# A change to a kernel

A Trainium2 kernel in raw Bass. Each change is traced through the code before it is run; then its result is given, and at the end why.

## The inputs

From the reference program:

~~~python
D_MODEL = 1024
BATCH = 1
SEQ = 1024
DEPTH = 1
DEC_BATCH = 8
DEC_SEQ = 8
PAST_LEN = 256
PAGE_SIZE = 128
CONV_WIDTH = D_MODEL // 2
SB_HEADS = 8
SB_HEAD_DIM = 64
SB_WIDTH = SB_HEADS * SB_HEAD_DIM
KSIZE = 3
D_FF = 2816
PLE_DIM = 256
Q_BLOCK = 128
EPS = 1e-6
SB_BIAS_INIT = -6.0
IN_SIZES = [CONV_WIDTH] * 3 + [SB_WIDTH] * 3 + [D_MODEL] * 2
N_IN = sum(IN_SIZES)
IN_SPLITS = np.cumsum(IN_SIZES)[:-1].tolist()
kernel_name = "gated_shortconv_stickbreaking_convffn_decode_step"
_drawn_inputs = setup_inputs
def setup_inputs(seed: int = 0) -> dict:
    key = jax.random.key(seed)
    ks = iter(jax.random.split(key, 40))
    f32 = jnp.float32
    n_pages = PAST_LEN // PAGE_SIZE
    n_used = DEC_BATCH * n_pages
    n_pool = n_used + n_used // 4
    def nrm(shape, scale=1.0):
        return jax.random.normal(next(ks), shape, f32) * scale
    def gain(shape):
        return 1.0 + 0.05 * jax.random.normal(next(ks), shape, f32)
    x_prompt = nrm((BATCH, SEQ, D_MODEL))
    x_sample = nrm((DEC_BATCH, DEC_SEQ, D_MODEL))
    cache_k = nrm((DEPTH, n_pool, PAGE_SIZE, SB_HEADS, SB_HEAD_DIM))
    cache_v = nrm((DEPTH, n_pool, PAGE_SIZE, SB_HEADS, SB_HEAD_DIM))
    state_conv = nrm((DEPTH, DEC_BATCH, KSIZE - 1, CONV_WIDTH))
    state_ffn_conv = nrm((DEPTH, DEC_BATCH, KSIZE - 1, 2 * D_FF))
    page_table = jax.random.permutation(next(ks), n_pool)[:n_used].reshape(DEC_BATCH, n_pages).astype(jnp.int32)
    p_prompt = nrm((DEPTH, BATCH, SEQ, PLE_DIM))
    p_sample = nrm((DEPTH, DEC_BATCH, DEC_SEQ, PLE_DIM))
    return {
        "x_prompt": x_prompt, "x_sample": x_sample,
        "cache_k": cache_k, "cache_v": cache_v,
        "state_conv": state_conv, "state_ffn_conv": state_ffn_conv,
        "page_table": page_table, "p_prompt": p_prompt, "p_sample": p_sample,
        "g_pre_mix": gain((DEPTH, D_MODEL)),
        "w_in": nrm((DEPTH, D_MODEL, N_IN), D_MODEL ** -0.5),
        "w_conv_a": nrm((DEPTH, KSIZE, CONV_WIDTH), KSIZE ** -0.5),
        "w_a": nrm((DEPTH, CONV_WIDTH, D_MODEL), CONV_WIDTH ** -0.5),
        "w_b": nrm((DEPTH, SB_WIDTH, D_MODEL), SB_WIDTH ** -0.5),
        "sb_bias": SB_BIAS_INIT + nrm((DEPTH, SB_HEADS), 0.1),
        "w_o": nrm((DEPTH, D_MODEL, D_MODEL), D_MODEL ** -0.5),
        "g_post_mix": gain((DEPTH, D_MODEL)),
        "g_pre_ffn": gain((DEPTH, D_MODEL)),
        "w_up": nrm((DEPTH, D_MODEL, 2 * D_FF), D_MODEL ** -0.5),
        "w_conv_f": nrm((DEPTH, KSIZE, 2 * D_FF), KSIZE ** -0.5),
        "b_conv_f": nrm((DEPTH, 2 * D_FF), 0.01),
        "w_down": nrm((DEPTH, D_FF, D_MODEL), D_FF ** -0.5),
        "g_post_ffn": gain((DEPTH, D_MODEL)),
        "w_ple": nrm((DEPTH, PLE_DIM, D_MODEL), PLE_DIM ** -0.5),
        "g_ple_gate": gain((DEPTH, D_MODEL)),
        "w_ple_gate": nrm((DEPTH, D_MODEL, D_MODEL), D_MODEL ** -0.5),
        "g_post_ple": gain((DEPTH, D_MODEL)),
    }
def setup_inputs(seed=0):
    import zlib
    import numpy as np
    out = dict(_drawn_inputs(seed))
    spreads = {}
    factors = {'sb_bias': 8.0, 'b_conv_f': 7.739, 'g_ple_gate': 5.719}
    for name, (base, spread) in spreads.items():
        noise = np.random.default_rng([zlib.crc32(name.encode()), seed]).standard_normal(out[name].shape)
        drawn = base * np.exp(spread * noise) if base else spread * noise
        out[name] = __import__('jax').numpy.asarray(drawn.astype(out[name].dtype))
    for name, factor in factors.items():
        out[name] = (out[name] * factor).astype(out[name].dtype)
    return out
~~~

## The kernel

This version passes the check below. Parts that the changes do not touch are left out, as marked.

~~~python
from contextlib import ExitStack, contextmanager
import concourse.bass as bass
from concourse import mybir
F32 = mybir.dt.float32
F32R = mybir.dt.float32r
I32 = mybir.dt.int32
ALU = mybir.AluOpType
ACT = mybir.ActivationFunctionType
ds = bass.ds
P = 128
D = 1024
KD = D // P
SEQ = 1024
NB, NT = 8, 8
NS = NB * NT
TOK = SEQ + NS
GROUPS = [(0, 384), (384, 384), (768, 320)]
NG = 3
BLK = SEQ // P
CW = 512
NC4 = CW // P
# ... lines 22 to 24 left out
PAGES = 2
EPS = 1e-6
SCALE = 64 ** -0.5
BIG = 1.0e30
FAR = -BIG / SCALE
# ... lines 30 to 54 stand in the diff
    for units in ([3] * 40 + [6] * 8 + [3] * 8 + [(27, 3)] + [3] * 3 + [3, 3, 12, 12, 3, 3] * 10 + [12] * 2
                  + [(6, 12), (3, 12)] + [3] * 8):
        gap, k = units if isinstance(units, tuple) else (0, units)
        n += gap + k
        ends.append(n)
    return ends
ENDS = job_ends()
LAST_UP = NC4 * 10 + 8 + 8 + 4 + 60 - 1
WIDE0, WIDE1 = ENDS[NC4 * 10 + 16] - 3, ENDS[LAST_UP + 2]
XHI1 = 2 * NC4 + KD * NG
XHI2 = XHI1 + KD * NG + NFF + 2 * NG
class Count:
    def __init__(self):
        self.base, self.turn = 0, None
    def at(self, d=0):
        v = self.base + d
        return v if self.turn is None else v + self.turn
    def step(self, k=1):
        self.base += k
        return self.at()
@contextmanager
def loop(eng, n, adds):
    with eng.Fori(0, n) as it:
        before = {c: c.base for c in adds}
        for c, per in adds.items():
            c.turn = it * per
        yield it
        for c, per in adds.items():
            assert c.base - before[c] == per, (list(adds.values()), [x.base - before[x] for x in adds])
            c.turn = None
    for c, per in adds.items():
        c.base = before[c] + n * per
def build(nc, inp, out, gate_spill):
    with ExitStack() as ctx:
        def sem(name):
            return ctx.enter_context(nc.semaphore(name))
        BASE = 16512
        TOP = 229368
        def at(name, shape, offset, dt=F32):
            size = 4
            for x in shape[1:]:
                size *= x
            assert BASE + offset + size <= TOP, (name, offset + size)
            return nc.alloc_sbuf_tensor_at(name, shape, dt, offset=BASE + offset)
# ... lines 99 to 101 left out
            def take(self, name, shape, dt=F32):
                size = 4
                for x in shape[1:]:
                    size *= x
                t = at(name, shape, self.p, dt)
                self.p += (size + 31) // 32 * 32
                assert self.p <= self.end, (name, self.p, self.end)
                return t
# ... lines 110 to 115 left out
        ch, cl, oh, ol = (a.take(n, [P, NC4, TOK], F32R) for n in ("ch", "cl", "oh", "ol"))
        y = at("y", [P, KD, TOK], R1)
        xn2 = at("xn2", [P, BLK, D], R1 + ACTS)
        a = Region(R1 + ACTS, R2)
        fh, fl = a.take("fh", [P, 2, TOK], F32R), a.take("fl", [P, 2, TOK], F32R)
        pn = at("pn", [P, BLK + 1, PLE], R2 - 9 * PLE * 4)
        ple = at("ple", [P, KD, TOK], R1 + ACTS)
        on = at("on", [P, 2, 3, D], R1 + ACTS)
        xn = at("xn", [P, BLK + 1, D], R2)
        cout = at("cout", [P, NC4, TOK], R2)
        oT = at("oT", [P, NC4, TOK], R2 + NC4 * TOK * 4)
# ... lines 127 to 134 left out
        ident = a.take("ident", [P, P])
# ... lines 136 to 139 left out
        farb = a.take("farb", [P, 2, P])
        fars = a.take("fars", [P, 384])
        bfars = a.take("bfars", [P, 384])
        gains = a.take("gains", [P, 6 * KD])
        bias = a.take("bias", [P, 8])
        bias2 = a.take("bias2", [P, 8])
        qbd = a.take("qbd", [P, NB, 2, NT])
# ... lines 147 to 153 left out
        xn2s = a.take("xn2s", [NS, D])
        trif, compf = a.take("trif", [P, P]), a.take("compf", [P, P])
        gnat = a.take("gnat", [6 * KD, P])
        brow = a.take("brow", [1, 8])
        a = Region(R2 + ACTS, R3)
        qh, kh = a.take("qh", [P, TOK], F32R), a.take("kh", [P, TOK], F32R)
        qf, kf = at("qf", [P, TOK], a.p), at("kf", [P, TOK], a.p + TOK * 4)
        ql, kl = a.take("ql", [P, TOK], F32R), a.take("kl", [P, TOK], F32R)
# ... lines 162 to 173 stand in the diff
        lh = [a2.take(f"lh{i}", [P, 512], F32R) for i in range(2)]
        aa = [a2.take(f"aa{i}", [P, 512]) for i in range(2)]
        cwr = a2.take("cwr", [2 * NB + 3, P])
        so = a2.take("so", [P, 18])
        sot = a2.take("sot", [2 * NB, 2, P])
        cwt = a2.take("cwt", [P, 19])
        pgt = a2.take("pgt", [1, NB * PAGES], I32)
        ks = a2.take("ks", [P, NS])
# ... lines 182 to 198 left out
        banks = [nc.alloc_psum_tensor(f"bank{i}", [P, 512], F32) for i in range(8)]
# ... lines 200 to 202 left out
        sb_ = banks[3:5]
        pb_ = banks[5:7]
        mb_ = banks[6:8]
        ob_ = banks[7]
# ... lines 207 to 218 left out
        so_out = sem("so_out")
# ... lines 220 to 230 left out
        a_m = sem("a_m")
        a_abs, a_exp, a_ln, a_lhi, a_a = (sem(n) for n in ("a_abs", "a_exp", "a_ln", "a_lhi", "a_a"))
# ... lines 233 to 235 left out
        a_xhi = sem("a_xhi")
# ... lines 237 to 245 left out
        d_qbd = sem("d_qbd")
        d_qk = sem("d_qk")
        d_z, d_sp, d_llo, d_sub = (sem(n) for n in ("d_z", "d_sp", "d_llo", "d_sub"))
        d_so = sem("d_so")
# ... lines 250 to 252 left out
        d_mrg = sem("d_mrg")
        d_cg = sem("d_cg")
        d_act = sem("d_act")
        d_e = sem("d_e")
        sp_held, pe_held = sem("sp_held"), sem("pe_held")
# ... lines 258 to 263 stand in the diff
        ck = inp["cache_k"].rearrange("l n p h d -> (l n) p (h d)")
        cvv = inp["cache_v"].rearrange("l n p h d -> (l n) p (h d)")
        NPOOL = ck.shape[0]
        w_in = inp["w_in"].rearrange("l (k p) n -> p (l k) n", p=P)
        w_a = inp["w_a"].rearrange("l (k p) n -> p (l k) n", p=P)
# ... lines 269 to 284 left out
        cp_o = out["conv_prompt"].rearrange("l n t c -> (l n t) c")
        cs_o = out["conv_sample"].rearrange("l b t c -> (l b t) c")
        fp_o = out["ffn_conv_prompt"].rearrange("l n t c -> (l n t) c")
        fs_o = out["ffn_conv_sample"].rearrange("l b t c -> (l b t) c")
        IN_COLS = [(3 * CW, P), (4 * CW, P), (5 * CW, P), (CW, P), (2 * CW, P), (0, P),
                   (6 * CW, 2 * P), (6 * CW + P, 2 * P), (6 * CW + D, 2 * P), (6 * CW + D + P, 2 * P)]
        NIN = len(IN_COLS)
        NJOBS = NIN * NC4 + 8 + 8 + 4 + 60 + 2 + 2 + 8
        def block_rows(b):
            return P if b < BLK else NS
# ... lines 295 to 309 left out
        def _(sp):
# ... lines 311 to 334 left out
            for g in range(NG):
                bs = [b for b in group_blocks(g) if b < BLK]
                sp.dma_start(xn[:, bs[0]:bs[-1] + 1, :], xp[:, bs[0]:bs[-1] + 1, :]).then_inc(x_in[g], 16)
                if g == NG - 1:
                    sp.dma_start(xn[0:NS, BLK, :], xsm).then_inc(x_in[g], 16)
# ... lines 340 to 349 left out
            def rows_in(c):
                sp.dma_start(cwr[0:2 * NB, :], st_c[:, ds(c * P, P)]).then_inc(cwr_in, 16)
                sp.dma_start(cwr[2 * NB:2 * NB + 3, :], wc[:, ds(c * P, P)]).then_inc(cwr_in, 16)
            def cached(c, q, dst, src, done):
                for i in range(4):
# ... lines 355 to 357 left out
                    sp.dma_start(dst(q, i), src[ds(page, 1), :, ds(c * P, P)].rearrange("o p d -> p (o d)")).then_inc(done, 16)
            def keys(c, q):
                cached(c, q, lambda q, i: pk[:, q % 2, i, :], ck, pk_in[q % 2])
            def values(c, q):
                cached(c, q, lambda q, i: pv[:, 4 * q + i, :], cvv, pv_in)
# ... lines 363 to 419 left out
            def gates(m, s):
                for h in range(2):
                    sp.dma_start(gat[2 * s + h][:, :], gate_spill[ds(h * KD + m, 1), :, :].rearrange("o p t -> p (o t)")).then_inc(gat_in[s], 16)
# ... lines 423 to 467 left out
            sp.dma_start(pn[:, 0:BLK, :], pp).then_inc(p_in, 16)
            sp.dma_start(pn[0:NS, BLK, :], psm).then_inc(p_in, 16)
# ... lines 470 to 483 left out
        def _(pool):
# ... lines 485 to 503 left out
            g.memset(qbd[:, :, :, :], 0.0).then_inc(g_const, 1)
# ... lines 505 to 532 left out
            pool.wait_ge(a_m, 1)
# ... lines 534 to 613 left out
        def _(act):
            s_ = nc.scalar
            me = Count()
            job, unit, sqn, mis, rtn = Count(), Count(), Count(), Count(), Count()
# ... lines 618 to 623 left out
            fld = Count()
# ... lines 625 to 629 left out
            def whi():
# ... lines 631 to 634 left out
                s_.activation(wh[s][:, :], raw[s][:, :], ACT.Copy).then_inc(a_hi, 1)
                job.step()
            pmn = Count()
            def evac(ops, done=None, b=None):
                b = mb_[mis.base % 2] if b is None else b
                mis.step()
                if done is None:
                    act.wait_ge(p_m, pmn.step())
                else:
                    act.wait_ge(p_av, done)
                for i, (dst, src) in enumerate(ops(b)):
                    ins = s_.activation(dst, src, ACT.Copy)
                ins.then_inc(a_m, 1)
            def square(src, gr):
# ... lines 649 to 652 left out
                s_.activation(sq[k % 2][:, 0:GROUPS[gr][1]], src, ACT.Square).then_inc(a_sq, 1)
            def square_summed(src, gr, i):
# ... lines 655 to 660 left out
                s_.activation(sq[k % 2][:, 0:GROUPS[gr][1]], src, ACT.Square).then_inc(a_sq, 1)
            def rsqrt(summed=False):
                for gr in range(NG):
# ... lines 664 to 667 left out
                    then(s_.activation(part(rt[:, :], gr), part(ms[:, :], gr), ACT.Ln))
                    s_.activation(part(rt[:, :], gr), part(rt[:, :], gr), ACT.Exp, scale=-0.5).then_inc(a_rt, 1)
            def tables(name):
                s_.preload_act_table_set(name)
            tables("natural_log_exp_and_others")
            for gr in range(NG):
                for k in range(KD):
                    act.wait_ge(p_unit, unit.step())
                    b = ub[(unit.base - 1) % 3][:, 0:GROUPS[gr][1]]
                    s_.activation(part(xh[:, k, :], gr), b, ACT.Copy)
                    square_summed(b, gr, gr * KD + k)
                if gr == 0:
                    evac(lambda b: [(gains[:, :], b[:, 0:6 * KD])])
                    evac(lambda b: [(bias[:, :], b[:, 0:8])])
# ... lines 682 to 685 left out
            stn = [Count() for _ in range(NG)]
            for g in range(NG):
                act.sem_inc(stg_out[g], 16)
                stn[g].base = 16
            vno, soo, att = Count(), Count(), Count()
            def pair(c):
                def rounded(hi, src, u):
                    for g in range(NG):
                        act.wait_ge(d_unit, punit.at(u + g + 1))
# ... lines 695 to 705 stand in the diff
                    if kind == 0:
                        act.wait_ge(stg_out[g], stn[g].at())
                        dst = stg[g][:, :].rearrange("p (b n) -> p b n", n=P)
                    else:
                        dst = vn[:, 3 * g:3 * g + 3, :]
                    def ops(b):
# ... lines 712 to 714 left out
                        return [(dst[:, 0:2, :], b[:, 0:2, :]), (dst[0:NS, 2, :], b[0:NS, 2, :])]
                    evac(ops, b=ob_)
                    act.wait_ge(a_m, mis.at())
                    o, os_, sm = (kp_o, ks_o, stg_out[g]) if kind == 0 else (vp_o, vs_o, vn_out)
                    nb = 3 if g < 2 else 2
                    act.dma_start(o[:, 3 * g:3 * g + nb, ds(c * P, P)], dst[:, 0:nb, :]).then_inc(sm, 16)
                    if g == 2:
                        act.dma_start(os_[:, ds(c * P, P)], dst[0:NS, 2, :]).then_inc(sm, 16)
                    if kind == 0:
                        stn[g].step(16 if g < 2 else 32)
# ... lines 725 to 727 left out
                for g in range(NG):
                    stn[g].step(64)
                for n in range(SLOTS):
                    if n >= 1 and n - 1 < NSTEP:
                        s = n - 1
                        w = step_shape(s)[1]
                        act.wait_ge(d_sp, att.at(s + 1))
                        if s - 2 in COMPS:
                            act.wait_ge(p_comp, cmp.at(COMPS.index(s - 2) + 1))
                        elif s >= 2:
                            act.wait_ge(p_tri, att.at(s - 1))
                        s_.activation(lh[s % 2][:, 0:w], tt[s % 3][:, 0:w], ACT.Copy).then_inc(a_lhi, 1)
                    if n >= 2 and n - 2 < NSTEP:
# ... lines 741 to 749 stand in the diff
                            act.wait_ge(p_comp, cmp.at(COMPS.index(n - 3) + 1))
                        elif n >= 3:
                            act.wait_ge(p_tri, att.at(n - 2))
                        w = step_shape(n)[1]
                        t = tt[n % 3][:, 0:w]
                        s_.activation(t, z[n % 3][:, 0:w], ACT.Abs).then_inc(a_abs, 1)
                        act.wait_ge(a_abs, att.at(n + 1))
                        s_.activation(t, t, ACT.Exp, scale=-1.0).then_inc(a_exp, 1)
                        act.wait_ge(a_exp, att.at(n + 1))
                        s_.activation(t, t, ACT.Ln, bias=1.0).then_inc(a_ln, 1)
                    if FILL_AT.get(n, 1) % 3 == 0:
                        whi()
# ... lines 762 to 804 stand in the diff
                    xhn.step()
            gn = [Count(), Count()]
            mrg = Count()
            tables("sigmoid_and_others")
            def merge(s):
                act.wait_ge(gat_in[s], gn[s].step(32))
                for h in range(2):
                    s_.activation(gat[2 * s + h][:, :], gat[2 * s + h][:, :], ACT.Sigmoid).then_inc(a_sig, 1)
            def merge_hi(m):
                for gr in range(NG):
                    act.wait_ge(d_x, mrg.step())
                    s_.activation(part(bh[:, ds(m, 1), :].rearrange("p o t -> p (o t)"), gr), ma[gr][:, 0:GROUPS[gr][1]],
# ... lines 817 to 819 left out
            with loop(act, 4, {fld: 12, job: 2, mrg: 6, xhn: 6, gn[0]: 32, gn[1]: 32}) as t:
# ... lines 821 to 824 left out
                fld.step(12)
            unit.base += 48
            def squares(m):
                for gr in range(NG):
                    act.wait_ge(d_unit, unit.step())
                    square(part(y[:, ds(m, 1), :].rearrange("p o t -> p (o t)"), gr), gr)
# ... lines 831 to 834 left out
            with loop(act, 4, {fld: 6, job: 2, unit: 6, sqn: 6, gsn: 6}) as t:
# ... lines 836 to 838 left out
                fld.step(6)
# ... lines 840 to 842 left out
            def update(done, n):
                for gr in range(NG):
                    for k in range(KD):
                        act.wait_ge(done, n.step())
                        s_.activation(part(bh[:, k, :], gr), part(y[:, k, :], gr), ACT.Copy).then_inc(a_xhi, 1)
# ... lines 848 to 853 left out
            def rows(pr):
                evac(lambda b: [(fw[pr][:, :, :], b[:, 0:40].rearrange("p (h n) -> p h n", h=2))])
            def gelu():
                act.wait_ge(d_cg, cgn.step())
                s_.activation(cg[:, :], cg[:, :], ACT.Gelu_apprx_tanh).then_inc(a_gelu, 1)
            def act_hi(k):
                act.wait_ge(d_act, acn.step())
                s_.activation(fh[:, k, :], cg[:, :], ACT.Copy).then_inc(a_xhi, 1)
                xhn.step()
            def states(t):
                act.wait_ge(so_out, soo.at())
                evac(lambda b: [(fsot[:, :, :], b[0:18, 0:2 * P].rearrange("r (h n) -> r h n", h=2))])
                act.wait_ge(a_m, mis.at())
                for h in range(2):
                    act.dma_start(fp_o[:, ds(t * P + h * FF, P)], fsot[0:2, h, :]).then_inc(so_out, 16)
                    act.dma_start(fs_o[:, ds(t * P + h * FF, P)], fsot[2:18, h, :]).then_inc(so_out, 16)
# ... lines 870 to 897 left out
            act.wait_ge(so_out, soo.at())
# ... lines 899 to 910 left out
            for i in range(2 * NG):
                act.wait_ge(p_unit, unit.step())
                gr, k = i // 2, i % 2
                s_.activation(part(ph[:, k, :], gr), ub[(unit.base - 1) % 3][:, 0:GROUPS[gr][1]], ACT.Copy).then_inc(a_xhi, 1)
# ... lines 915 to 928 left out
            def gate(m):
                for gr in range(NG):
                    act.wait_ge(d_unit, unit.step())
                    t = tmp[gr][:, 0:GROUPS[gr][1]]
                    s_.activation(t, t, ACT.Sigmoid).then_inc(a_sig, 1)
# ... lines 934 to 948 left out
            for i in range(NG * KD):
# ... lines 950 to 955 left out
                if gr < 2:
                    s_.activation(o, b, ACT.Copy).then_inc(a_nat, 1)
                else:
                    s_.activation(o[:, 0:2, :], b[:, 0:2, :], ACT.Copy)
                    s_.activation(o[0:NS, 2, :], b[0:NS, 2, :], ACT.Copy).then_inc(a_nat, 1)
# ... lines 961 to 964 left out
                elif k % 4 == 3 and gr == 2:
                    act.wait_ge(a_nat, i + 1)
                    act.dma_start(yp_o[:, 3 * gr:BLK, half], on[:, 0, 0:2, half]).then_inc(y_out[0], 16)
                    act.dma_start(ys_o[:, half], on[0:NS, 0, 2, half]).then_inc(y_out[0], 16)
        @block.vector
        def _(dve):
# ... lines 971 to 1019 left out
            pm, mis, att, stn, son = Count(), Count(), Count(), [Count() for _ in range(NG)], Count()
# ... lines 1021 to 1041 left out
            def pair(c):
# ... lines 1043 to 1055 left out
                for h in range(2):
                    rows = slice(64 * h, 64 * h + 64)
                    ins = v.tensor_copy(qbd[rows, :, h, :], qf[rows, SEQ:TOK].rearrange("p (b q) -> p b q", q=NT))
                ins.then_inc(d_qbd, 1)
                wlo()
                def rest(lo, src, hi, gr, copied):
                    dve.wait_ge(a_qk, qkn.step())
                    if gr == NG - 1:
                        dve.wait_ge(d_qbd, qbn.at(copied))
# ... lines 1065 to 1070 left out
                v.tensor_copy(ks[:, :], kf[:, SEQ:TOK]).then_inc(d_qbd, 1)
                wlo()
                dve.wait_ge(p_m, pm.at(5))
                for gr in range(NG):
                    scaled(part(vT[:, :], gr), bank(gr), gr)
                    dve.wait_ge(p_m, pm.at(6 + gr))
# ... lines 1077 to 1080 left out
                def fill(i):
# ... lines 1082 to 1086 left out
                    if i == 0:
                        for g in range(NG):
                            dve.wait_ge(stg_out[g], stn[g].at(16 if g < 2 else 32))
                        v.memset(uc[:, 0:2], 0.0)
                        dve.wait_ge(a_m, mis.at(1))
# ... lines 1092 to 1097 left out
                    elif kind == 1:
                        scaled(tm1[:, 0:w], b, gr)
                        dve.wait_ge(d_unit, unit.at())
                        for d, cols in padded(uc, gr):
                            then(v.tensor_tensor(d, like(tm1[:, 0:w][:, cols], d), d, ALU.mult))
                        if gr == 2:
                            cc = cout[:, ds(c, 1), :].rearrange("p o t -> p (o t)")
                            wts = [cwt[:, 16 + j:17 + j] for j in range(3)]
                            dve.wait_ge(p_m, pm.at(0))
                            v.tensor_copy(so[:, 0:2], uc[:, SEQ:SEQ + 2])
                            v.tensor_copy(so[:, 2:18].rearrange("p (b t) -> p b t", t=2), us[:, :, NT:NT + 2]).then_inc(d_so, 1)
                            taps.append(conv(uc, split_cols(cc), wts, None, None))
                    elif kind == 2:
                        scaled(tm1[:, 0:w], b, gr)
                        dve.wait_ge(d_unit, unit.at())
                        cc = part(cout[:, ds(c, 1), :].rearrange("p o t -> p (o t)"), gr)
                        then(v.tensor_tensor(cc, cc, tm1[:, 0:w], ALU.mult))
                    else:
                        dve.wait_ge(stg_out[gr], stn[gr].at((16 if gr < 2 else 32) + 16 * (kind - 3)))
                        scaled(stg[gr][:, 0:w], b, gr)
                for n in range(SLOTS):
                    if n >= 1 and n - 1 < NSTEP:
                        s = n - 1
                        w = step_shape(s)[1]
                        dve.wait_ge(a_ln, att.at(s + 1))
                        t = tt[s % 3][:, 0:w]
                        v.scalar_tensor_tensor(out=t, in0=z[s % 3][:, 0:w], scalar=0.0, in1=t, op0=ALU.max, op1=ALU.add).then_inc(d_sp, 1)
                    if n >= 2 and n - 2 < NSTEP:
                        s = n - 2
                        o, w = step_shape(s)[:2]
                        dve.wait_ge(p_tri, att.at(s + 1))
                        v.tensor_tensor(z[s % 3][:, 0:w], z[s % 3][:, 0:w], pb_[s % 2][:, o:o + w], ALU.subtract).then_inc(d_sub, 1)
                    if n < NSTEP:
                        _, w, dg, _, _ = step_shape(n)
                        dve.wait_ge(p_s, att.at(n + 1))
                        if n >= 3:
# ... lines 1134 to 1145 stand in the diff
                    if n >= 1 and n - 1 < NSTEP:
                        s = n - 1
                        w = step_shape(s)[1]
                        dve.wait_ge(a_lhi, att.at(s + 1))
                        v.tensor_tensor(ll[s % 3][:, 0:w], tt[s % 3][:, 0:w], f(lh[s % 2][:, 0:w]), ALU.subtract).then_inc(d_llo, 1)
# ... lines 1151 to 1157 left out
                att.step(NSTEP)
                mis.step(M_ITER)
                pm.step(PM_ITER)
                for gr in range(NG):
                    stn[gr].step(80 if gr < 2 else 96)
            mis.base = pm.base = 2
            for g in range(NG):
                stn[g].base = 16
            with loop(dve, NC4, {job: NIN, unit: 3 * NIN, mis: M_ITER, pm: PM_ITER, att: NSTEP, stn[0]: 80, stn[1]: 80,
                                 stn[2]: 96, qkn: 2 * NG, qbn: 2, me: PAIR_SELF}) as c:
                pair(c)
            dve.wait_ge(d_self, me.at())
            for src, hi, lo in ((cout, ch, cl), (oT, oh, ol)):
                for k in range(NC4):
# ... lines 1172 to 1174 left out
            def merge(m, s):
# ... lines 1176 to 1187 left out
                for gr in range(NG):
                    dve.wait_ge(a_xhi, xhn.step())
                    hi = part(bh[:, ds(m, 1), :].rearrange("p o t -> p (o t)"), gr)
                    lo = part(bl[:, ds(m, 1), :].rearrange("p o t -> p (o t)"), gr)
                    v.tensor_tensor(lo, ma[gr][:, 0:GROUPS[gr][1]], f(hi), ALU.subtract).then_inc(d_mrg, 1)
                dve.wait_ge(d_mrg, mg.step(NG))
            with loop(dve, 4, {job: 2, unit: 12, xhn: 6, sg: 4, mg: 6}) as t:
# ... lines 1195 to 1197 left out
            def plain(m):
                for gr in range(NG):
                    b = bank(gr)
                    v.tensor_copy(part(y[:, ds(m, 1), :].rearrange("p o t -> p (o t)"), gr), b).then_inc(d_unit, 1)
            with loop(dve, 4, {job: 2, unit: 6}) as t:
# ... lines 1203 to 1242 left out
            def states_in(pr, back):
                dve.wait_ge(a_m, mf.at(back))
# ... lines 1245 to 1263 left out
            def states_out(back):
                dve.wait_ge(p_m, pmf.at(back))
# ... lines 1266 to 1269 left out
                ins.then_inc(d_so, 1)
# ... lines 1271 to 1370 left out
        def _(pe):
            t_ = nc.tensor
            job, unit, mis, att, cmp = Count(), Count(), Count(), Count(), Count()
# ... lines 1374 to 1402 left out
            def stat():
                for gr in range(NG):
                    b = free_bank()[:, 0:GROUPS[gr][1]]
                    pe.wait_ge(g_ss, ssn.base)
                    t_.matmul(b, ones[:, :], part(ss[:, :], gr), start=True, stop=True).then_inc(p_unit, 1)
            ssn, sqn = Count(), Count()
            ssn.base = 2
            def summed(i):
# ... lines 1411 to 1413 left out
                t_.matmul(banks[3 + gr][:, 0:GROUPS[gr][1]], ones[:, :], sq[j % 2][:, 0:GROUPS[gr][1]],
                          start=(k == 0), stop=(k == KD - 1), skip_group_check=True).then_inc(p_sum, 1)
            def misc():
                pe.wait_ge(a_m, mis.at(-1))
                b = mb_[mis.base % 2]
                mis.step()
                return b
            pe.wait_ge(g_const, 2)
            def turned(b, src, rows=P):
                return t_.transpose(b, src, ident[0:rows, 0:rows])
            def x_turned(gr, k, nat, smp):
                b = free_bank()
                for j, bl_ in enumerate(group_blocks(gr)):
                    if bl_ < BLK:
                        ins = turned(b[:, j * P:(j + 1) * P], nat[:, bl_, k * P:(k + 1) * P])
                    else:
                        ins = turned(b[:, j * P:j * P + NS], smp[:, k * P:(k + 1) * P], NS)
                ins.then_inc(p_unit, 1)
            for i in range(NG * KD + 2):
                gr, k = i // KD, i % KD
                if i < NG * KD:
                    if k == 0:
                        pe.wait_ge(x_in[gr], 32 if gr == 2 else 16)
                    x_turned(gr, k, xn, xn[0:NS, BLK, :])
                if i >= 2:
                    summed(i - 2)
                if i == KD:
                    pe.wait_ge(const_in, 16 * 7)
                    t_.transpose(mb_[0][:, 0:6 * KD], gnat[:, :], ident[0:6 * KD, 0:6 * KD]).then_inc(p_m, 1)
                    t_.matmul(mb_[1][:, 0:8], ones[0:1, :], brow[:, :], start=True, stop=True).then_inc(p_m, 1)
                    mis.base = 2
            pe.wait_ge(d_const, 1)
            cwn, pkn, pvn, son, qn, qkn = Count(), [Count(), Count()], Count(), Count(), Count(), Count()
            def pair():
                u0 = unit.base
                def once():
                    pe.wait_ge(a_m, mis.at())
                    mis.step()
                    return ob_
                b = once()
                pe.wait_ge(cwr_in, cwn.step(32))
                pe.sem_inc(pe_held, 1)
                turned(b[:, 0:19], cwr[:, :], 19).then_inc(p_m, 1)
                def past(q):
                    b = once()
                    pe.wait_ge(pk_in[q % 2], pkn[q % 2].step(64))
                    for i in range(4):
                        ins = turned(b[:, i * P:(i + 1) * P], pk[:, q % 2, i, :])
                    ins.then_inc(p_m, 1)
                def new_rows(src, u, gr):
                    pe.wait_ge(d_unit, unit.at(u + gr + 1 - (unit.base - u0)))
                    b = once()
                    for j, bl_ in enumerate(group_blocks(gr)):
# ... lines 1467 to 1472 stand in the diff
                past(0)
                begin_job()
# ... lines 1475 to 1513 stand in the diff
                def within(s):
                    o, w, dg, first, last = step_shape(s)
# ... lines 1516 to 1522 stand in the diff
                            c = pb_[s % 2][:, j * P:(j + 1) * P]
                            ins = both(c, tri, s, j * P, (j + 1) * P, j == 0)
                            for i in range(j):
                                ins = both(c, full, s, i * P, (i + 1) * P, False)
                        ins.then_inc(p_tri, 1)
                def rest(s):
                    o, w, dg, first, last = step_shape(s)
                    pe.wait_ge(d_sub, att.at(s + 1))
                    both(pb_[s % 2][:, o:o + w], comp, s, 0, w, False).then_inc(p_comp, 1)
                def values(j):
                    o, w, dg, first, last = step_shape(j)
                    if first:
                        obank[0] = once()
                    b, kb = obank[0], STEPS[j][1]
# ... lines 1537 to 1555 stand in the diff
                        if gr == 0:
                            begin_job()
                        fbank[0] = free_bank()[:, 0:GROUPS[gr][1]]
                    (h, l), xhi, xlo, b = tall(s, k), part(xh[:, k, :], gr), part(xl[:, k, :], gr), fbank[0]
                    t_.matmul(b, h, xhi, start=(k == 0), stop=False, skip_group_check=True)
                    t_.matmul(b, h, xlo, start=False, stop=False, skip_group_check=True)
                    ins = t_.matmul(b, l, xhi, start=False, stop=(k == KD - 1), skip_group_check=True)
                    if k == KD - 1:
# ... lines 1564 to 1581 stand in the diff
                        rest(n - 2)
# ... lines 1583 to 1591 stand in the diff
            def branches(s, first=False):
                begin_job()
                for i, (hi, lo) in enumerate(((ch, cl), (oh, ol))):
                    if not first:
                        for gr in range(NG):
                            tile(gr, s, hi, lo, range(NC4 * i, NC4 * (i + 1)), NC4 * i)
                        continue
                    bs = [free_bank()[:, 0:GROUPS[gr][1]] for gr in range(NG)]
                    for k in range(NC4):
                        h, l = tall(s, NC4 * i + k)
                        pe.wait_ge(d_xlo, NC4 * i + k + 1)
                        for gr, b in enumerate(bs):
                            xhi, xlo = part(hi[:, k, :], gr), part(lo[:, k, :], gr)
                            t_.matmul(b, h, xhi, start=(k == 0), stop=False, skip_group_check=True)
                            t_.matmul(b, h, xlo, start=False, stop=False, skip_group_check=True)
                            ins = t_.matmul(b, l, xhi, start=False, stop=(k == NC4 - 1), skip_group_check=True)
                            if k == NC4 - 1:
# ... lines 1609 to 1611 left out
            with loop(pe, 3, {job: 2, unit: 12}):
# ... lines 1613 to 1615 left out
            for gr in range(NG):
                b = free_bank()[:, 0:GROUPS[gr][1]]
                for k in range(KD):
                    pe.wait_ge(d_mrg, NG * k + gr + 1)
                    (h, l), xhi, xlo = tall(0, k), part(bh[:, k, :], gr), part(bl[:, k, :], gr)
                    t_.matmul(b, h, xhi, start=(k == 0), stop=False)
                    t_.matmul(b, h, xlo, start=False, stop=False)
                    ins = t_.matmul(b, l, xhi, start=False, stop=(k == KD - 1))
# ... lines 1624 to 1627 left out
            with loop(pe, 3, {job: 2, unit: 6}):
# ... lines 1629 to 1642 left out
            xlo.base = 2 * NC4
# ... lines 1644 to 1650 left out
            def rows_turned():
# ... lines 1652 to 1656 left out
                ins.then_inc(p_m, 1)
            def states_turned():
                pe.wait_ge(d_so, son.step())
# ... lines 1660 to 1662 left out
                ins.then_inc(p_m, 1)
# ... lines 1664 to 1769 left out
~~~

## The check

Each version is built for the chip and then run in the instruction-level simulator with its race detector on. The run must end, and the outputs must be finite and agree with the reference within bounds. A version can fail by a data race, a semaphore race, a deadlock, NaN or inf, wrong values, a read of memory that it has not written, or a refusal by the build. The simulator fills memory that was never written with NaN and refuses most reads of bytes that still belong to an earlier tile.

## Change 1, to the kernel above

~~~diff
--- before.py
+++ after.py
@@ -30,25 +30,30 @@
 UW = SEQ + 2 + NB * (NT + 2)
 US = SEQ + 2
 GAINS = ["g_pre_mix", "g_post_mix", "g_pre_ffn", "g_post_ffn", "g_ple_gate", "g_post_ple"]
-STEPS = [(qh, kb, h) for qh in range(2) for kb in range(4 * qh + 3, -1, -1) for h in range(2)]
-NPS = len(STEPS)
-NSTEP = NPS + 1
-SAMPLE = NPS
+STEPS = [None] + [(qh, kb, h) for qh in range(2) for kb in range(4 * qh + 3, -1, -1) for h in range(2)]
+NSTEP = len(STEPS)
+SAMPLE = 0
+SAMPLE_SLOT = 12
 SLOTS = NSTEP + 3
 IN_FILL = 21
 PIECES = IN_FILL * KD // SLOTS
 assert PIECES * SLOTS == IN_FILL * KD
 AHEAD = 1
 FILL_AT = {(KD * i + KD - 1) // PIECES: i for i in range(IN_FILL)}
-M_ITER = 16
-PM_ITER = 13
+M_ITER = 14
+PM_ITER = 12
 def step_shape(s):
     if s == SAMPLE:
         return 0, 384, True, True, True
     qh, kb, _ = STEPS[s]
     q0 = max(kb * P, qh * 512)
     return q0 - qh * 512, qh * 512 + 512 - q0, kb >= 4 * qh, kb == 4 * qh + 3, kb == 0
-LASTS = [s for s in range(NPS) if step_shape(s)[4] and s % 2]
+FIRSTS = [s for s in range(1, NSTEP, 2) if step_shape(s)[3]]
+LASTS = [s for s in range(2, NSTEP, 2) if step_shape(s)[4]]
+def out_count(s):
+    if s == SAMPLE:
+        return LASTS[0] + 1
+    return s if s <= LASTS[0] else s + 1
 COMPS = [s for s in range(NSTEP) if not step_shape(s)[4]]
 def job_ends():
     n, ends = KD * NG, []
@@ -162,12 +167,13 @@
         vT = a.take("vT", [P, TOK])
         pk = at("pk", [P, 2, 4, P], a.p - TOK * 4)
         vn = a.take("vn", [P, BLK + 1, P])
-        pkT = a.take("pkT", [P, PAGES * NB * P])
+        pkT = a.take("pkT", [P, 2, 4 * P])
+        tm1 = a.take("tm1", [P, 384])
+        aas = a.take("aas", [P, 384])
         a2 = Region(R3T, RTOP)
         pv = a2.take("pv", [P, PAGES * NB, P])
         uc = at("uc", [P, UW], a2.p)
         stg = [a2.take(f"stg{i}", [P, 384]) for i in range(NG)]
-        tm1 = a2.take("tm1", [P, 384])
         z = [a2.take(f"z{i}", [P, 512]) for i in range(3)]
         ll = [at(f"ll{i}", [P, 512], a2.p + i * 2048, F32R) for i in range(3)]
         tt = [a2.take(f"tt{i}", [P, 512]) for i in range(3)]
@@ -258,6 +264,7 @@
         p_unit = sem("p_unit")
         p_m = sem("p_m")
         p_sum = sem("p_sum")
+        p_pages = sem("p_pages")
         p_s, p_tri, p_comp, p_av = (sem(n) for n in ("p_s", "p_tri", "p_comp", "p_av"))
         xp = inp["x_prompt"].rearrange("n (b p) d -> p (n b) d", p=P)
         xsm = inp["x_sample"].rearrange("b t d -> (b t) d")
@@ -695,11 +702,14 @@
                         s_.activation(part(hi[:, :], g), part(src[:, :], g), ACT.Copy).then_inc(a_qk, 1)
                 evac(lambda b: [(cwt[:, :], b[:, 0:19])], b=ob_)
                 whi()
-                evac(lambda b: [(pkT[:, 0:512], b[:, :])], b=ob_)
+                evac(lambda b: [(pkT[:, 0, :], b[:, :])], b=ob_)
                 whi()
                 rounded(qh, qf, 0)
                 for q in range(1, 4):
-                    evac(lambda b: [(pkT[:, q * 512:(q + 1) * 512], b[:, :])], b=ob_)
+                    if q >= 2:
+                        act.wait_ge(p_pages, pgn.at(q - 1))
+                    evac(lambda b: [(pkT[:, q % 2, :], b[:, :])], b=ob_)
+                pgn.step(4)
                 whi()
                 rounded(kh, kf, 3)
                 def natural(kind, g):
@@ -741,9 +751,10 @@
                         s = n - 2
                         w = step_shape(s)[1]
                         act.wait_ge(d_sub, att.at(s + 1))
-                        if s >= 2:
-                            act.wait_ge(p_av, att.at(s - 1))
-                        s_.activation(aa[s % 2][:, 0:w], z[s % 3][:, 0:w], ACT.Exp).then_inc(a_a, 1)
+                        if s >= 3:
+                            act.wait_ge(p_av, att.at(out_count(s - 2)))
+                        a = aas if s == SAMPLE else aa[s % 2]
+                        s_.activation(a[:, 0:w], z[s % 3][:, 0:w], ACT.Exp).then_inc(a_a, 1)
                     if n < NSTEP:
                         act.wait_ge(d_z, att.at(n + 1))
                         if n - 3 in COMPS:
@@ -762,43 +773,42 @@
                     if n < NG - 1:
                         natural(1, n + 1)
                     s = n - 3
-                    if s == SAMPLE:
+                    if s in LASTS:
+                        qh_ = STEPS[s][0]
+                        evac(lambda b: [(oT[:, ds(c, 1), qh_ * 512:qh_ * 512 + 512].rearrange("p o t -> p (o t)"), b[:, :])],
+                             att.at(out_count(s)), ob_)
+                    if n == SAMPLE_SLOT:
                         def ops(b):
                             src = b[:, 0:P].rearrange("p (b h q) -> p b h q", b=NB, h=2)
-                            r = []
+                            r = [(sot[0:2, 0, :], b[0:2, P:2 * P]), (sot[:, 1, :], b[0:2 * NB, 2 * P:3 * P])]
                             for h in range(2):
                                 rows = slice(64 * h, 64 * h + 64)
                                 r.append((oT[rows, ds(c, 1), SEQ:TOK].rearrange("p o (b q) -> p (o b) q", q=NT), src[rows, :, h, :]))
                             return r
-                        evac(ops, att.at(s + 1), ob_)
-                    elif s in LASTS:
-                        qh_ = STEPS[s][0]
-                        evac(lambda b: [(oT[:, ds(c, 1), qh_ * 512:qh_ * 512 + 512].rearrange("p o t -> p (o t)"), b[:, :])],
-                             att.at(s + 1), ob_)
+                        act.wait_ge(p_m, pmn.step())
+                        evac(ops, att.at(out_count(SAMPLE)), ob_)
+                        act.wait_ge(a_m, mis.at())
+                        act.dma_start(cp_o[:, ds(c * P, P)], sot[0:2, 0, :]).then_inc(so_out, 16)
+                        act.dma_start(cs_o[:, ds(c * P, P)], sot[:, 1, :]).then_inc(so_out, 16)
+                        soo.step(32)
                 vno.step(64)
                 att.step(NSTEP)
                 cmp.step(len(COMPS))
                 fld.step(3 * NIN)
                 punit.step(3 * NIN)
-                evac(lambda b: [(sot[0:2, 0, :], b[0:2, 0:P])], b=ob_)
-                act.wait_ge(a_m, mis.at())
-                act.dma_start(cp_o[:, ds(c * P, P)], sot[0:2, 0, :]).then_inc(so_out, 16)
-                evac(lambda b: [(sot[:, 1, :], b[0:2 * NB, 0:P])], b=ob_)
-                act.wait_ge(a_m, mis.at())
-                act.dma_start(cs_o[:, ds(c * P, P)], sot[:, 1, :]).then_inc(so_out, 16)
-                soo.step(32)
                 act.wait_ge(vn_out, vno.at())
                 act.wait_ge(so_out, soo.at())
-            punit = Count()
+            punit, pgn = Count(), Count()
             punit.base = KD * NG
             cmp = Count()
             turn_jobs = (NIN, 3 * NIN)
-            with loop(act, NC4, {fld: 3 * NIN, punit: 3 * NIN, job: NIN, mis: M_ITER, pmn: PM_ITER, att: NSTEP, cmp: len(COMPS), stn[0]: 80, stn[1]: 80,
+            with loop(act, NC4, {fld: 3 * NIN, punit: 3 * NIN, pgn: 4, job: NIN, mis: M_ITER, pmn: PM_ITER, att: NSTEP, cmp: len(COMPS), stn[0]: 80, stn[1]: 80,
                                  stn[2]: 96, vno: 64, soo: 32}) as c:
                 pair(c)
             unit.base += 3 * NIN * NC4
             act.wait_ge(p_unit, ENDS[39])
             act.wait_ge(d_unit, ENDS[39])
+            act.wait_ge(a_m, mis.at())
             for src, dst in ((cout, ch), (oT, oh)):
                 for k in range(NC4):
                     s_.activation(dst[:, k, :], src[:, k, :], ACT.Copy).then_inc(a_xhi, 1)
@@ -1134,12 +1144,13 @@
                             dve.wait_ge(a_a, att.at(n - 2))
                         zz, b = z[n % 3], sb_[n % 2]
                         o = 0
-                        if n < SAMPLE and dg:
+                        h = (n - 1) % 2
+                        if n != SAMPLE and dg:
                             o = P
-                            ins = v.scalar_tensor_tensor(out=zz[:, 0:P], in0=b[:, 0:P], scalar=SCALE, in1=farb[:, n % 2, :],
+                            ins = v.scalar_tensor_tensor(out=zz[:, 0:P], in0=b[:, 0:P], scalar=SCALE, in1=farb[:, h, :],
                                                          op0=ALU.mult, op1=ALU.add)
                         if o < w:
-                            off = bias2[:, n % 2:n % 2 + 1] if n < SAMPLE else 0.0
+                            off = bias2[:, h:h + 1] if n != SAMPLE else 0.0
                             ins = v.tensor_scalar(zz[:, o:w], b[:, o:w], SCALE, off, ALU.mult, ALU.add)
                         ins.then_inc(d_z, 1)
                     i = FILL_AT.get(n)
@@ -1467,6 +1478,20 @@
                         w = block_rows(bl_)
                         ins = turned(b[0:w, j * P:(j + 1) * P], src[:, bl_ * P:bl_ * P + w])
                     ins.then_inc(p_m, 1)
+                flat = qbd[:, :, :, :].rearrange("p b h q -> p (b h q)")
+                sbank = sb_[SAMPLE % 2]
+                def masks():
+                    pe.wait_ge(d_qbd, qn.at(1))
+                    t_.matmul(sbank[:, 0:384], ident[:, :], bfars[:, :], start=True, stop=True, skip_group_check=True)
+                def pages(q):
+                    for i in range(4):
+                        e = 4 * q + i
+                        ins = t_.matmul(sbank[:, P + 16 * e:P + 16 * e + 16], pkT[:, q % 2, i * P:(i + 1) * P],
+                                        flat[:, 16 * (e % NB):16 * (e % NB) + 16], start=False, stop=True, skip_group_check=True)
+                    ins.then_inc(p_pages, 1)
+                def new_keys():
+                    pe.wait_ge(d_qbd, qn.step(2))
+                    t_.matmul(sbank[0:NS, 0:P], ks[:, :], flat, start=False, stop=True, skip_group_check=True).then_inc(p_s, 1)
                 begin_job()
                 for gr in range(NG):
                     tile(gr, (job.base - 1) % 2, xh, xl)
@@ -1475,39 +1500,34 @@
                 for gr in range(NG):
                     tile(gr, (job.base - 1) % 2, xh, xl)
                     past(gr + 1)
+                    if gr == 0:
+                        masks()
+                    pages(gr)
                 begin_job()
                 for gr in range(NG):
                     tile(gr, (job.base - 1) % 2, xh, xl)
                     new_rows(kf, 3, gr)
+                    if gr == 0:
+                        pages(3)
+                    if gr == 1:
+                        new_keys()
                 new_rows(vT, 6, 0)
                 obank = {}
                 def scores(j):
                     o, w, dg, first, last = step_shape(j)
-                    if j >= 2:
-                        pe.wait_ge(d_z, att.at(j))
-                    if j == 0:
+                    pe.wait_ge(d_z, att.at(j))
+                    if j == FIRSTS[0]:
                         pe.wait_ge(d_qk, qkn.at(2 * NG - 1))
-                    elif first:
+                    elif j == FIRSTS[1]:
                         pe.wait_ge(d_qk, qkn.at(2 * NG))
                     qh_, kb, _ = STEPS[j]
                     q0, keys = qh_ * 512 + o, slice(kb * P, (kb + 1) * P)
                     for i, (k, q) in enumerate(((kh, qh), (kh, ql), (kl, qh))):
                         for h in range(2):
                             rows = slice(64 * h, 64 * h + 64)
-                            ins = t_.matmul(sb_[h][:, 0:w], k[rows, keys], q[rows, q0:q0 + w], start=(i == 0), stop=(i == 2))
+                            ins = t_.matmul(sb_[(j + h) % 2][:, 0:w], k[rows, keys], q[rows, q0:q0 + w], start=(i == 0), stop=(i == 2))
                             if i == 2:
                                 ins.then_inc(p_s, 1)
-                def sample_scores():
-                    b = sb_[SAMPLE % 2]
-                    pe.wait_ge(d_z, att.at(SAMPLE - 1))
-                    pe.wait_ge(d_qbd, qn.step(2))
-                    flat = qbd[:, :, :, :].rearrange("p b h q -> p (b h q)")
-                    t_.matmul(b[:, 0:384], ident[:, :], bfars[:, :], start=True, stop=True, skip_group_check=True)
-                    t_.matmul(b[0:NS, 0:P], ks[:, :], flat, start=False, stop=True, skip_group_check=True)
-                    for e in range(PAGES * NB):
-                        ins = t_.matmul(b[:, P + 16 * e:P + 16 * e + 16], pkT[:, e * P:(e + 1) * P],
-                                        flat[:, 16 * (e % NB):16 * (e % NB) + 16], start=False, stop=True, skip_group_check=True)
-                    ins.then_inc(p_s, 1)
                 def both(out_, w_, s, a, b_, start):
                     t_.matmul(out_, w_[:, :], lh[s % 2][:, a:b_], start=start, stop=False, skip_group_check=True)
                     return t_.matmul(out_, w_[:, :], ll[s % 3][:, a:b_], start=False, stop=True, skip_group_check=True)
@@ -1516,7 +1536,7 @@
                     pe.wait_ge(d_llo, att.at(s + 1))
                     if first and s >= 2:
                         pe.wait_ge(d_sub, att.at(s - 1))
-                    if s < SAMPLE:
+                    if s != SAMPLE:
                         both(pb_[s % 2][:, o:o + w], tri, s, 0, w, first).then_inc(p_tri, 1)
                     else:
                         for j in range(3):
@@ -1537,19 +1557,23 @@
                     for h in range(2):
                         pe.wait_ge(a_a, att.at(j + h + 1))
                         rows = slice(64 * h, 64 * h + 64)
-                        t_.matmul(b[rows, o:o + w], vn[:, kb, rows], aa[h][:, 0:w], start=first, stop=last,
+                        t_.matmul(b[rows, o:o + w], vn[:, kb, rows], aa[(j + h) % 2][:, 0:w], start=first, stop=last,
                                   skip_group_check=True).then_inc(p_av, 1)
-                def sample_values():
-                    s = SAMPLE
-                    pe.wait_ge(a_a, att.at(s + 1))
-                    b = once()
+                def conv_states(b):
+                    pe.wait_ge(d_so, son.step())
+                    turned(b[0:2, P:2 * P], so[:, 0:2])
+                    turned(b[0:2 * NB, 2 * P:3 * P], so[:, 2:18]).then_inc(p_m, 1)
+                def sample_new(b):
+                    pe.wait_ge(a_a, att.at(SAMPLE + 1))
                     pe.wait_ge(pv_in, pvn.step(256))
-                    t_.matmul(b[:, 0:P], vn[0:NS, BLK, :], aa[s % 2][0:NS, 0:P], start=True, stop=False, skip_group_check=True)
-                    for e in range(PAGES * NB):
+                    t_.matmul(b[:, 0:P], vn[0:NS, BLK, :], aas[0:NS, 0:P], start=True, stop=False, skip_group_check=True)
+                def sample_pages(b, q):
+                    for e in range(4 * q, 4 * q + 4):
                         c = 16 * (e % NB)
-                        ins = t_.matmul(b[:, c:c + 16], pv[:, e, :], aa[s % 2][:, P + 16 * e:P + 16 * e + 16],
+                        ins = t_.matmul(b[:, c:c + 16], pv[:, e, :], aas[:, P + 16 * e:P + 16 * e + 16],
                                         start=False, stop=(e == PAGES * NB - 1), skip_group_check=True)
-                    ins.then_inc(p_av, 1)
+                    if q == 3:
+                        ins.then_inc(p_av, 1)
                 def piece(i, k):
                     gr, s = i % 3, (job.base - (0 if i % 3 == 0 and k == 0 else 1)) % 2
                     if k == 0:
@@ -1564,18 +1588,22 @@
                         ins.then_inc(p_unit, 1)
                 fbank = [None]
                 for n in range(SLOTS):
-                    if n == SAMPLE:
-                        sample_scores()
-                    elif n < NPS and n % 2 == 0:
+                    if n % 2 and n < NSTEP:
                         scores(n)
-                    if n - 3 == SAMPLE:
-                        sample_values()
-                    elif n >= 4 and n % 2 == 0 and n - 4 < NPS:
+                    if n % 2 and 0 < n - 4 < NSTEP and n - 4 != FIRSTS[1]:
                         values(n - 4)
-                    for q in range(PIECES * n, PIECES * (n + 1)):
-                        if q == PIECES * n + AHEAD and 0 <= n - 2 < NSTEP:
+                    for i in range(PIECES):
+                        if i == AHEAD and 0 <= n - 2 < NSTEP:
                             within(n - 2)
-                        piece(*divmod(q, KD))
+                        piece(*divmod(PIECES * n + i, KD))
+                        if n == SAMPLE_SLOT and 1 <= i <= 4:
+                            if i == 1:
+                                b = once()
+                                conv_states(b)
+                                sample_new(b)
+                            sample_pages(b, i - 1)
+                        if i == 3 and n - 4 == FIRSTS[1]:
+                            values(n - 4)
                     if n < NG - 1:
                         new_rows(vT, 6, n + 1)
                     if n - 2 in COMPS:
@@ -1583,9 +1611,6 @@
                 att.step(NSTEP)
                 cmp.step(len(COMPS))
                 qkn.step(2 * NG)
-                pe.wait_ge(d_so, son.step())
-                turned(once()[0:2, 0:P], so[:, 0:2]).then_inc(p_m, 1)
-                turned(once()[0:2 * NB, 0:P], so[:, 2:18]).then_inc(p_m, 1)
             with loop(pe, NC4, {job: NIN, unit: 3 * NIN, mis: M_ITER, att: NSTEP, cmp: len(COMPS), cwn: 32,
                                 pkn[0]: 128, pkn[1]: 128, pvn: 256, son: 1, qn: 2, qkn: 2 * NG}):
                 pair()
~~~

### Trace

1. The hunks in order.
 - Constants: `SAMPLE` moves from step 24 to step 0. `M_ITER` goes 16 to 14 and `PM_ITER` 13 to 12. `FIRSTS`, `LASTS`, `out_count` are set.
 - Buffers: `pkT` becomes two slots, and `tm1` moves next to it with a new `aas`.
 - Semaphore: `p_pages` is added.
 - ACT: the `pkT` evacuations alternate slots. Exp writes `aas` for the sample. The sample and convolution-state evacuations merge at slot 12. A last `a_m` wait appears.
 - DVE: the head index becomes `(n - 1) % 2`.
 - PE: `masks`, `pages`, `new_keys` run in the key and value jobs. `scores` and `values` run on odd slots. `conv_states`, `sample_new`, `sample_pages` run in slot 12.

2. Constants. There are 8 + 16 prompt steps plus the sample, so `NSTEP` = 25, `SLOTS` = 28, `PIECES` = 6. First steps are 1, 2 and 9, 10, giving `FIRSTS` = [1, 9]. Last steps are 7, 8 and 23, 24, giving `LASTS` = [8, 24]. `COMPS` is 1..6 and 9..22. `step_shape(0)` returns before it unpacks `None`.

3. Do the misc counts agree? `once()` runs for cwr 1, past 4, key rows 3, value rows 3, obank at 1, sample, obank at 9: 14. ACT evacuates 1 + 4 + 6 + 3 = 14. On `p_m`: 1 + 4 + 3 + 3 + 1 = 12, and ACT consumes 11 inside `evac` plus the explicit `act.wait_ge(p_m, pmn.step())`. Both match the constants.

4. `p_av` order. `values(1,3,5,7)` at slots 5, 7, 9, 11 give 8. Slot 12 gives 9 from `sample_pages(b, 3)`. `values(9)` at slot 13 gives 10 and 11, and `values(23)` at slot 27 ends at 25. `out_count` gives 8 for step 8, 9 for the sample, 10 for step 9, 25 for step 24. All agree.

5. Can Exp hang on these? Step s runs in ACT slot s + 2. Step 3 in slot 5 needs 1, from `values(1)`, which needs `a_a` 2 and 3 from slots 3 and 4. Step 11 in slot 13 needs 10, from `values(9)`, which needs `a_a` 10 and 11 from slots 11 and 12, and the sample evacuation from slot 12. PE places `within(11)` at piece 1, ahead of `values(9)` at piece 3, so nothing circles.

6. Buffers of Exp. `aa[s % 2]` was last read by step s - 2, covered for s >= 3. Step 2 follows step 0, which wrote `aas`, and the previous turn's `aa` reads ended before ACT's wait for 25. `aas` is read in slot 12, and ACT waits on 9 before the next turn. PE reads `aa[(j + h) % 2]`, matching the writer.

7. `pkT`. `pages(q)` for q = 0..2 follows `past(q + 1)`, whose `once()` waits until evacuation q has counted. `pages(3)` follows `new_rows(kf, 3, 0)`, whose `once()` covers evacuation 3. Writes of slot q % 2 for q = 2, 3 wait `pgn.at(q - 1)`, the completion of `pages(q - 2)`. For the next turn, `p_s` comes from `new_keys` after `pages(3)`, then `d_z`, which ACT has waited on.

8. Is there a cycle through `p_pages`? Evacuation 2 needs `pages(0)`, which needs `d_qbd` 1. DVE gives that after the query copy, before `rest` waits for `a_qk`. ACT performs `rounded(qh, qf, 0)` before evacuation 1. `new_keys` needs `d_qbd` 2, and the `ks` copy precedes DVE's `pm.at(5)` and value waits. PE has done job 1 by then. The order is open.

9. Sample score bank. `sbank` is bank 3. `masks` writes all 384 columns with start=True, the rest accumulates, and no printed write to bank 3 falls between. The Trainium skill's PSUM page says the bits stay set until another first matmul on that bank. The previous reader is z of step 24. `values(23)` waited `a_a` 25, which lies behind it. In turn 0 the sums of bank 3 are behind the scaled query that `d_qbd` follows.

10. `scores(j)`, j odd, waits `d_z` >= j, thus step j - 1 is read. It writes bank j % 2 for step j and the other for j + 1, and DVE reads `sb_[n % 2]`. `p_s` then counts sample, 1, 2, up to 24. At j = 1, `d_z` 1 comes from DVE slot 0, whose `p_s` 1 is already issued. Head index: step 1 has h = 0 and `(1 - 1) % 2` = 0.

11. Scan banks. Step 2 starts on `pb_[0]` after `d_sub` 1, so the sample subtraction is over. Its start clears the bits of stale sample columns, and step 4's new columns overwrite. Step 1 uses `pb_[1]`, last used by step 23 behind the same `a_a`. `tt[0]` for step 3 waits `p_tri` 1, as 0 is not in `COMPS`.

12. Slot 12 in `ob_`. `once()` waits for the step 8 evacuation from ACT slot 11. Transposes land in columns 128:256 and 256:384. `sample_new` then starts on 0:128, which clears bits, not data. ACT waits both `p_m` 12 and `p_av` 9 before any read, so no engine meets PE in bank 7. `d_so` comes from fill 5 at DVE slot (47)//6 = 7.

13. `so` and `sot`. DVE rewrites `so` after `pm.at(0)`, which includes `conv_states`, the last `p_m` of a turn. The DMA out of `sot` waits on `a_m` of an increment placed on the last activation. ScalarE's queue is strict FIFO per the Trainium skill's PSUM page, and the end-of-pair `so_out` wait covers reuse. Partitions 0:2 and 0:16 match source and target.

14. Space. `pkT` shrinks by 4096 bytes, and `tm1` and `aas` add 3072, so region `a` shrinks by 1024. `uc` needs 4424 bytes and the three `stg` 4608, so removing `tm1` behind them does not expose `z`.

15. Early reads with unseen writers. `bfars` is read at job 1 instead of slot 24, and its writer is left out. `masks` waits for `d_qbd` 1, which covers a DVE writer ahead of the query copy. `pv_in` 256 is needed at slot 12 instead of 27, and the SP order of those loads is left out. The later tenants of the bytes of `tm1` and `aas` are also not shown. No printed line breaks these.

16. The printed counts, banks and slots all close. The riskiest new access is `masks` and `pages` writing bank 3 so early. `pe.wait_ge(d_qbd, qn.at(1))` and the earlier `a_a` wait close it. Remaining doubt lies in the SP load order and in the writer of `bfars`. The forecast is a pass, with a hang or a race as the remaining alternatives.

Verdict before the run: it passes the check (chance of passing: 79 in 100).

### Result

The version passed the check. It also gave the right result on a Trainium2 chip.

## Why change 1 passed

A near version failed with a data race:

~~~text
RaceCondition: Single-core race (core 0)
READ(oT_64) without proper synchronization with prior op WRITE(oT_64) which is Activation instruction #737, but this READ is only synchronized with Activation instructions through #736.
Prior Instruction I-3245 : ACT Activation out=[dt.float32@oT_64_set:R[Activation_tmp_3243][[4352, 128], [1, 512]]] in=[dt.float32@bank7_set:[[512, 128], [1, 512]], 0, 1, 0] func=ActivationFunctionType.Copy  update:S[a_m]++1
Current Instruction I-3267 : ACT Activation out=[dt.float32r@oh_53_set+3264:[[4352, 128], [1, 1088]]] in=[dt.float32@oT_64_set+3264:[[4352, 128], [1, 1088]], 0, 1, 0] func=ActivationFunctionType.Copy  update:S[a_xhi]++1
~~~

From that version to this one:

~~~diff
--- before.py
+++ after.py
@@ -809,4 +809,5 @@
             act.wait_ge(p_unit, ENDS[39])
             act.wait_ge(d_unit, ENDS[39])
+            act.wait_ge(a_m, mis.at())
             for src, dst in ((cout, ch), (oT, oh)):
                 for k in range(NC4):
~~~

The easiest place to break is the end of the last turn. The removed block ended each turn with two `sot` evacuations, each followed by `act.wait_ge(a_m, mis.at())`. Those waits came after the last evacuations into `oT` (the last prompt step, numbered 23 there, and the sample), so they also covered them. The change moves them to slot 12, while step 24 is evacuated at n = 27. After that `ACT.Copy` the turn waits only on `vn_out` and `so_out`, then on `p_unit` and `d_unit`. None of these counts the activation that wrote `oT`.

`s_.activation(dst[:, k, :], src[:, k, :], ACT.Copy)` then reads `oT`. The added `act.wait_ge(a_m, mis.at())` before that loop makes ACT wait for its last `a_m` increment. The near version lacks only this line. Its message names I-3245, a 512-column write from bank7 with `S[a_m]++1`, and I-3267, which reads `oT` at +3264 = 3 * 1088, the slice k = 3. The read is synchronized only through #736, and the write is #737.

The rule comes from the message: on ACT, a read on the same engine still needs a wait that covers the write, or an explicit drain. In the kernel before the change, the removed waits protected these lines.

The trace in hindsight. The forecast was right, but the deciding place was never tested. Step 1 lists "A last `a_m` wait appears" and no later step asks what it guards. Step 13 treats only `so` and `sot`, and no step lists what else the removed waits had covered.

Step 16 is false in "The riskiest new access is `masks` and `pages` writing bank 3": the run ties the fault to the `oT` read after the loop, closed by the added `a_m` wait.

The counts recounted in steps 2 to 4 and the bytes of step 14 hold: 14 evacuations, 12 on `p_m`, 25 on `p_av`, 1024 bytes saved. Step 15 rested on left-out lines: the writer of `bfars`, the SP load order and later tenants. The pass settles these for the checker.

To carry over. When evacuations with their self-waits move earlier in a raw Bass loop, list every earlier write on that engine that the removed waits also covered, and check that each later same-engine read, including those after the loop, still has a wait.
